# A change to a kernel

A Trainium2 kernel in raw Bass. Each change is traced through the code before it is run; then its result is given, and at the end why.

## The inputs

From the reference program:

~~~python
D_MODEL = 1024
BATCH = 1
SEQ = 256
DEPTH = 2
MIX_WIDTH = 2 * D_MODEL
HEAD_DIM = 128
HGRN_WIDTH = MIX_WIDTH // 2
NSA_WIDTH = MIX_WIDTH - HGRN_WIDTH
HGRN_HEADS = HGRN_WIDTH // HEAD_DIM
NSA_HEADS = NSA_WIDTH // HEAD_DIM
NSA_KV_GROUPS = 2
NSA_HEADS_PER_GROUP = NSA_HEADS // NSA_KV_GROUPS
KV_WIDTH = NSA_KV_GROUPS * HEAD_DIM
N_BRANCHES = 3
HGRN_CHUNK = 64
CMP_BLOCK = 32
CMP_STRIDE = 16
SEL_BLOCK = 64
N_SELECT = 16
WINDOW = 512
Q_BLOCK = 128
ROPE_THETA = 500000.0
ROT_DIM = HEAD_DIM // 4
NORM_EPS = 1e-6
FORCE_SCORE = 1e4
IN_SPLITS = (HGRN_WIDTH, HGRN_WIDTH, HGRN_WIDTH, HGRN_WIDTH,
             NSA_WIDTH, KV_WIDTH, KV_WIDTH, KV_WIDTH, KV_WIDTH, KV_WIDTH, KV_WIDTH,
             NSA_HEADS * N_BRANCHES, NSA_WIDTH)
IN_COLS = sum(IN_SPLITS)
CHUNK = 64
N_MEM = 256
EPS = 1e-6
NEG_INF = -1e30
RET_THETA = 10000.0
RET_HEADS = 4
RET_DK = 64
RET_DV = 128
MLA_HEADS = 8
MLA_Q_RANK = 256
MLA_KV_RANK = 128
MLA_NOPE = 64
MLA_ROPE = 32
MLA_DV = 64
def setup_inputs(seed=0):
    out = dict(first_inputs(seed))
    for name, value in second_inputs(seed + 1).items():
        if name != "x":
            out[name + "_2"] = value
    return out
def setup_inputs(seed=0):
    import zlib
    import numpy as np
    out = dict(_drawn_inputs(seed))
    spreads = {}
    factors = {'cmp_pos_k': 8.0,
     'cmp_b1_k': 8.0,
     'cmp_b1_v': 8.0,
     'mla_q_norm_2': 8.0,
     'mla_kv_norm_2': 5.565,
     'diff_lambda_2': 4.69}
    for name, (base, spread) in spreads.items():
        noise = np.random.default_rng([zlib.crc32(name.encode()), seed]).standard_normal(out[name].shape)
        drawn = base * np.exp(spread * noise) if base else spread * noise
        out[name] = __import__('jax').numpy.asarray(drawn.astype(out[name].dtype))
    for name, factor in factors.items():
        out[name] = (out[name] * factor).astype(out[name].dtype)
    return out
~~~

## The kernel

This version passes the check below. Parts that the changes do not touch are left out, as marked.

~~~python
import math
from contextlib import ExitStack
import numpy as np
import concourse.bass as bass
from concourse import mybir
F32 = mybir.dt.float32
F32R = mybir.dt.float32r
I32 = mybir.dt.int32
ALU = mybir.AluOpType
ACT = mybir.ActivationFunctionType
AX = mybir.AxisListType.X
P = 128
# ... lines 13 to 34 left out
    at = 0
# ... lines 36 to 49 left out
    end = np.arange(15) * 16 + 31
# ... lines 51 to 75 left out
CONSTS, COLS, FIXED = const_table()
# ... lines 77 to 81 left out
    def mark(self, sem, *names, by=1):
        self.count[sem.name] = self.count.get(sem.name, 0) + by
        for name in names:
            self.place[name] = (sem, self.count[sem.name])
        return sem, by
    def at(self, name):
        return self.place[name] if self.final else (None, 1)
    def last(self, sem):
        return sem, self.count[sem.name]
# ... lines 91 to 93 left out
    def wait_ge(self, sem, value):
        if sem is not None and self.seen.get(sem.name, 0) < value:
            self.seen[sem.name] = value
            self.eng.wait_ge(sem, value)
class Mute:
    def then_inc(self, sem, by):
        return self
    def wait_ge(self, sem, value):
        return self
# ... lines 103 to 109 left out
        self.prod = sem("s_prod")
        self.turned = sem("s_turned")
        self.attn = sem("s_attn")
# ... lines 113 to 120 left out
        self.vout = sem("s_vout")
        self.vstat = sem("s_vstat")
        self.vstep = sem("s_vstep")
# ... lines 124 to 136 left out
        self.i, self.ap, self.r, self.after = i, ap, r, after
# ... lines 138 to 140 left out
    def take(self):
        return Slot(*self.bufs.pop(0))
    def give(self, slot, *events):
        self.bufs.append((slot.i, slot.ap, slot.r, events))
class Piece:
    def __init__(self, i, src, k, n, cut):
        self.i, self.slot, self.src, self.k, self.n, self.cut = i, i % NRAW, src, k, n, cut
# ... lines 148 to 151 left out
        self.pairs, self.hi, self.lo = pairs, {}, {}
# ... lines 153 to 161 left out
def h3(ap, n):
    return ap.rearrange("p (h d) -> p h d", h=n)
def bc(ap, n):
    return ap.unsqueeze(2).to_broadcast([ap.shape[0], ap.shape[1], n])
# ... lines 166 to 173 left out
G_PRE, G_LB, G_F1, G_MIX, G_F2, G_CR, G_ON, G_BK, G_BV, G_QN, G_KN, G_PK, G_PV = (
    0, 16, 32, 64, 96, 128, 176, 178, 180, 182, 186, 192, 256)
TAB, TAB_LN = "exp_and_others", "natural_log_exp_and_others"
class Memory:
    def __init__(self, nc, ctx):
        def sb(name, shape, dt=F32):
            return ctx.enter_context(nc.sbuf_tensor(name, shape, dt))
# ... lines 181 to 188 left out
        self.swap = sb("swap", [P, 1024])
        self.gpost = sb("gpost", [P, 1024])
# ... lines 191 to 196 stand in the diff
        o, n = COLS[name]
# ... lines 198 to 204 stand in the diff
        if more == "align":
# ... lines 206 to 211 stand in the diff
        while live and plan.work < goal:
            step = next(side, "end")
            live = step != "end"
            if step == "rest":
                break
        yield
    yield from side
# ... lines 219 to 230 stand in the diff
        self.steps, self.work = [], 0
        self.U = Shelf([(m.units[:, i, :], m.units_r[:, i, :]) for i in range(NUNIT)])
        self.B = Shelf([(b[:, :], None) for b in m.banks])
        self.at = 0
        self.used, self.made, self.cuts = [], [], []
        self.n_split = self.n_ended = 0
        self.hold = True
        self.flip = 0
        self.n = 0
    def do(self, kind, **how):
        self.steps.append((kind, how))
# ... lines 242 to 265 left out
    def split_next(self, need=False):
# ... lines 267 to 284 left out
    def piece(self, src, k, n, cut=True):
# ... lines 286 to 292 left out
    def weight(self, w, r0, k, c0, n):
        per = min(k, PIECE // n)
        parts = []
        for k0 in range(0, k, per):
            some = min(per, k - k0)
            parts.append((k0, self.piece(rows(w, r0 + 128 * k0, some, c0, n), some, n)))
        return parts
# ... lines 300 to 303 left out
    def pairs(self, n):
        return Rows([(self.U.take(), self.U.take()) for _ in range(n)])
    def give_pairs(self, h, *events):
        for hi, lo in h.pairs:
            self.U.give(hi, *events)
            self.U.give(lo, *events)
# ... lines 310 to 316 left out
    def mm_tok(self, name, w, h, banks, k0=0, first=True, last=True):
        for pi, (kk0, p) in enumerate(w):
            for t in range(2):
                self.tok(name, p, t, banks[t], h, k0 + kk0, first and pi == 0, last and pi == len(w) - 1)
                yield 0
# ... lines 322 to 326 left out
        for pi, (k0, p) in enumerate(w):
# ... lines 328 to 342 left out
    def turn(self, name, src, need, dst, t, gains=None, scal=None, h=None):
# ... lines 344 to 357 left out
    def copy(self, name, need, dst, src, eng=None, after=()):
        self.do("copy", name=name, need=need, dst=dst, src=src, eng=eng or self.other(), after=after)
        return ("copied", name)
    def silu(self, name, need, dst, src, after=()):
        self.do("silu", name=name, need=need, dst=dst, src=src, after=after)
        return ("silu", name)
    def rope(self, name, need, src, dst, nh, hd, o, hf, tab, after=(), ready=()):
# ... lines 365 to 369 left out
    def scores(self, name, need, nh, L, of, steps, bias, scale):
        per = 512 // max(L, 128)
        u = self.U.take()
        p3 = u.ap[:, 0:nh * L].rearrange("p (h l) -> p h l", h=nh)
# ... lines 374 to 380 left out
        mx, sm = self.st(nh), self.st(nh)
        self.do("soft", name=name, nh=nh, p3=p3, mx=mx, sm=sm, scored=("scored", name, q))
        return u, p3, sm, ("soft", name)
    def turned(self, name, u, p3, nh, nkey, need, rows_=P):
        res = []
        for j in range(nkey):
            bank, w, eng = self.B.take(), self.U.take(), self.other()
            self.work += nh * rows_
            self.do("keys", name=name, j=j, nh=nh, p3=p3, need=need, rows_=rows_, bank=bank, dst=w, eng=eng)
            self.B.give(bank, ("keyed", name, j))
# ... lines 391 to 400 stand in the diff
    def head_rms(self, name, need, bank, nh, d, half=False):
        tmp = self.U.take()
        ss = self.st(nh)
# ... lines 404 to 408 left out
        ss = self.st(1)
# ... lines 410 to 412 left out
        tmp, made = row
        self.turn(name, tmp.ap, [made], None, t, gains=gains, h=h)
        self.U.give(tmp, ("turnp", name, 1))
class Seam:
    def __init__(self, plan, name, gain_order, yb=None, gsrc=None, half=False, norm=True):
        self.plan, self.name, self.yb, self.half, self.norm = plan, name, yb, half, norm
# ... lines 419 to 428 left out
    def turn(self, t):
        plan, name = self.plan, f"{self.name}.x{t}"
# ... lines 431 to 441 left out
            self.row[t] = plan.norm_a(f"{self.name}.n{t}", plan.xt[t].ap, [plan.x_made[t]])
# ... lines 443 to 451 stand in the diff
                    seam.turn_row0()
                if t:
# ... lines 454 to 461 stand in the diff
        seam.turn_row0()
    seam.turn(1)
# ... lines 464 to 466 left out
def make_plan(A, m, order):
    plan = Plan(A, m, order)
    U, B, do, st = plan.U, plan.B, plan.do, plan.st
    cst, gT = m.cst, m.gT
# ... lines 471 to 473 left out
    plan.xt = [U.take(), U.take()]
    plan.x_made = [("x_in",), ("x_in",)]
    plan.gp_used = None
# ... lines 477 to 484 left out
    bank = B.take()
# ... lines 486 to 500 left out
    def tables():
# ... lines 502 to 526 left out
        for tab, o, hf in (("ret", 0, 32), ("mla", 32, 16), ("dif", 48, 8)):
            for t in range(2):
# ... lines 529 to 534 stand in the diff
        def jobs():
            return [(f"{N}.kv{br}", plan.weight(w_in, 0, 8, c0, 512), [B.take(), B.take()])
                    for br, c0 in enumerate((5632, 6144))]
        made = []
        h = yield from begin(plan, seam, lambda: made.extend(jobs()) or made)
        early = [j[2] for j in made]
        def proj_tok(name, c0, n):
            banks = [[B.take()], [B.take()]]
            yield from plan.mm_tok(name, plan.weight(w_in, 0, 8, c0, n), h, banks)
            return [(banks[t][0], ("prod", name, t)) for t in range(2)]
        def proj_ch(name, c0, n):
# ... lines 546 to 551 stand in the diff
        for br in range(2):
            for t in range(2):
# ... lines 554 to 559 left out
                B.give(b, r)
# ... lines 561 to 571 stand in the diff
            for br in range(2):
                b = B.take()
                plan.work += 512
                do("k_turn", name=(N, br), ksrc=ksrc.ap, br=br, need=k_made, bank=b)
                c = plan.copy(f"{N}.kT{br}", [("k_turn", N, br)], kT.ap[:, br * 512:br * 512 + 512], b.ap,
                              after=kT.after)
# ... lines 578 to 585 stand in the diff
                rt = []
                for t, (b, pr) in enumerate((yield from proj_tok(f"{N}.q{g}", 4096 + 512 * g, 512))):
# ... lines 588 to 592 left out
                qrows.append((qs, rt))
# ... lines 594 to 610 stand in the diff
                posg = (G_PK if which == 0 else G_PV) + 32 * l
# ... lines 612 to 618 stand in the diff
                                   False)
# ... lines 620 to 642 left out
                if which == 0:
# ... lines 644 to 649 left out
                    plan.work += 30
# ... lines 651 to 666 stand in the diff
            plan.work += 3 * 8 * 256 + 512
# ... lines 668 to 671 left out
            do("gate_turn", name=N, src=u.ap, bank=b2, dst=both_gates)
            U.give(u, ("gate_turn", N))
# ... lines 674 to 694 stand in the diff
                    if br == 0:
                        krhs, k_need, bias = kcs[:, g * 16:g * 16 + 15], kc_made, cst(f"cmp{t}")
# ... lines 697 to 699 left out
                    q3 = h3(qT[g].ap, 4)
                    def of(hh, j, krhs=krhs, q3=q3, t=t):
# ... lines 702 to 744 stand in the diff
            tl, tc = U.take(), U.take()
# ... lines 746 to 772 left out
            yield from both(gate_f(), query())
            st_["qf", hg] = (q_, k_, bb, key[0], made_q[-1], ("key", H), ("log_key", H))
# ... lines 775 to 781 stand in the diff
                b = B.take()
# ... lines 783 to 787 left out
            def level(lev):
                R = U.take()
# ... lines 790 to 796 stand in the diff
                if li + depth < 8:
# ... lines 798 to 800 left out
                if lev == 128:
# ... lines 802 to 804 left out
                    a01x = plan.copy(f"{H}.a01", [("pairs", H, lev, 0)], a01.ap[:, 0:512], b.ap, "act", a01.after)
                    B.give(b, a01x)
                    U.give(R, ("pairs", H, lev, 0))
                else:
# ... lines 809 to 813 left out
                    old = lev
                    U.give(R, ("pairs", H, lev, 1))
# ... lines 816 to 868 stand in the diff
        N = f"{which}{l}"
        made = []
# ... lines 871 to 908 left out
        yb = [[B.take(), B.take()], [B.take(), B.take()]]
# ... lines 910 to 919 left out
        nxt = Seam(plan, f"{N}.y", gain_order, yb, A[f"{which}_norms_2"][l, 1:2, :], half=True, norm=norm)
        end = Rows(quads[4].pairs + quads[5].pairs)
# ... lines 922 to 927 left out
    def mixing(l, seam, mk):
        w_in = A["w_in_2"][l]
        N = f"m{l}"
        first_cols = ((1536, 416), (0, 512))
        made = []
# ... lines 933 to 945 left out
        def mla_in():
# ... lines 947 to 949 left out
            for t, (b, pr) in enumerate((yield from proj(1536, 416))):
                tmp = U.take()
                ss = st(2)
                M = f"{N}.l{t}"
# ... lines 954 to 970 left out
            for t in range(2):
# ... lines 972 to 974 left out
                for g in range(2):
                    M = f"{N}.qb{t}{g}"
# ... lines 977 to 1001 left out
            for what, src, dst in (("q", qs, qT), ("k", ks, kT)):
                for t in range(2):
                    for g in range(2):
                        b = B.take()
                        M = f"{N}.{what}T{t}{g}"
# ... lines 1007 to 1015 left out
        def mla():
# ... lines 1017 to 1020 left out
            def group(g):
                for t in range(2):
                    L = P * (t + 1)
                    M = f"{N}.a{g}{t}"
                    def of(i, j, t=t, L=L):
                        return (h3(qT[g].ap[0:96, :], 4)[:, i, t * P:t * P + P], h3(kT[g].ap[0:96, :], 4)[:, i, 0:L])
# ... lines 1027 to 1044 left out
        def diff():
# ... lines 1046 to 1077 left out
            def tile(t):
# ... lines 1079 to 1081 left out
                    def of(i, j, jj=jj):
                        return (h3(qT.ap[64 * jj:64 * jj + 64, :], 4)[:, i, t * P:t * P + P],
                                h3(kT.ap[64 * jj:64 * jj + 64, :], 4)[:, i, 0:L])
# ... lines 1085 to 1088 left out
                D = f"{N}.dd{t}"
# ... lines 1090 to 1162 left out
        g_made = [[], [], []]
# ... lines 1164 to 1192 left out
        acc = [U.take(), U.take()]
# ... lines 1194 to 1223 left out
        sT = plan.pairs(2)
# ... lines 1225 to 1228 left out
    def out_proj(name, wd, sT, turn, gsrc):
        yb = [[B.take(), B.take()], [B.take(), B.take()]]
        nxt = Seam(plan, name, gain_order, yb, gsrc)
# ... lines 1232 to 1239 stand in the diff
        N = f"k{l}"
        mm_ = [U.take(), U.take()]
# ... lines 1242 to 1250 left out
        kT, vv, k_made, v_made = kv
# ... lines 1252 to 1274 left out
        N = f"x{l}"
        seam.turn(1)
        kT, vv, k_made, v_made = kv
# ... lines 1278 to 1280 left out
        for _ in range(4):
# ... lines 1282 to 1291 left out
        qT = [U.take(), U.take()]
        q_made = [[], []]
# ... lines 1294 to 1309 left out
            def of(i, j, t=t):
                k = 2 * i + j
                return quad(qT[k // 4].ap)[:, k % 4, t * P:t * P + P], quad(kT[k // 4].ap)[:, k % 4, :]
# ... lines 1313 to 1315 left out
        for u_ in (*qT, *kT):
# ... lines 1317 to 1345 left out
    seam = Seam(plan, "in", gain_order)
    seam.turn(0)
    for l in range(2):
        seam = drive(first_layer(l, seam))
    do("load_swap", which=1, used=[("decay", "a1.h1")])
    for l in range(2):
        seam = drive(ffn(l, seam, "ffn1"))
        kv = ([], [], [], [])
        mk = mem_kv(l, kv)
        seam = drive(mixing(l, seam, mk))
        seam = drive(cross(l, seam, mk, kv))
        seam = drive(ffn(l, seam, "ffn2", norm=l == 0))
# ... lines 1358 to 1360 left out
def tensor_program(pe, m, s, ev, steps):
    hold, at, mark = Held(pe), ev.at, ev.mark
# ... lines 1363 to 1414 left out
    def turn(name, q, src, need, bank, **_):
        for n in (*need, *bank.after):
            hold.wait_ge(*at(n))
        for i in range(4):
            k = 4 * q + i
            turned = pe.transpose(bank.ap[:, i * P:i * P + P], src[:, k * P:k * P + P], ident)
        turned.then_inc(*mark(s.turned, ("turnp", name, q)))
    def scores(name, need, q, n, L, of, steps, bank, **_):
        for e in (*need, *bank.after):
            hold.wait_ge(*at(e))
        for i in range(n):
            for j in range(steps):
                left, right = of(q + i, j)
                score = pe.matmul(bank.ap[:, i * L:i * L + L], left, right, start=j == 0, stop=j == steps - 1,
                                  skip_group_check=True)
        score.then_inc(*mark(s.attn, ("scores", name, q)))
    def keys(name, j, nh, p3, need, rows_, bank, **_):
        for n in (*need, *bank.after):
            hold.wait_ge(*at(n))
# ... lines 1434 to 1447 stand in the diff
            hold.wait_ge(*at(n))
        for t in range(2):
            for g in range(2):
                i = (2 * br + t) * 256 + g * P
                turned = pe.transpose(bank.ap[:, g * 256 + t * P:g * 256 + t * P + P], ksrc[:, i:i + P], ident)
        turned.then_inc(*mark(s.turned, ("k_turn", *name)))
    def cmp_1(name, p, half, e4, bank, **_):
# ... lines 1455 to 1462 left out
        product.then_inc(*mark(s.prod, ("wdone", p.i), *([("cmp_1", name)] if half else [])))
# ... lines 1464 to 1509 left out
    def same(name, t, need, k_, q_, bank, **_):
# ... lines 1511 to 1515 left out
        score.then_inc(*mark(s.attn, ("pairs", name, 0, t)))
    def across(name, R, bank, **_):
# ... lines 1518 to 1522 left out
        for i in range(4):
            score = pe.matmul(bank.ap[:, i * P:i * P + P], r3[:, i, 0:P], r3[:, i, P:256], start=True, stop=True,
                              skip_group_check=True)
        score.then_inc(*mark(s.attn, ("pairs", name, 128, 0)))
    def within(name, lev, t, R, bank, **_):
# ... lines 1528 to 1532 left out
        for i in range(4):
# ... lines 1534 to 1544 stand in the diff
            product = pe.matmul(bank.ap[:, i * P:i * P + P], AT[:, i * P:i * P + P], vh[t][:, c0:c0 + P], start=t == 0,
                                stop=True, skip_group_check=True)
        product.then_inc(*mark(s.attn, ("hgrn_v", name, t)))
    def latent_turn(name, src, bank, **_):
# ... lines 1549 to 1551 left out
        for i in range(3):
            turned = pe.transpose(bank.ap[:, i * P:i * P + P], src[:, i * P:i * P + P], ident)
        turned.then_inc(*mark(s.turned, ("latent_turn", name)))
    def mla_q(name, p, need, qaT, t, g, bank, **_):
# ... lines 1556 to 1562 left out
        product.then_inc(*mark(s.prod, ("mla_q", name), *([("wdone", p.i)] if t and g else [])))
# ... lines 1564 to 1617 left out
    hold, at, mark, last = Held(act), ev.at, ev.mark, ev.last
# ... lines 1619 to 1624 left out
    def turn(name, q, bank, dst, t, scal, eng, **_):
        if eng == "act":
            hold.wait_ge(*at(("turnp", name, q)))
            for n in dst.after:
                hold.wait_ge(*at(n))
            if scal is not None:
                hold.wait_ge(*at(("gT",)))
            act.activation(seen(dst.ap, t), quad(bank.ap), ACT.Copy, scale=1.0 if scal is None else scal).then_inc(
                *mark(s.acopy, ("turned", name, q)))
# ... lines 1634 to 1639 left out
    def copy(name, need, dst, src, eng, after, **_):
        if eng == "act":
            for n in (*need, *after):
                hold.wait_ge(*at(n))
            act.activation(dst, src, ACT.Copy).then_inc(*mark(s.acopy, ("copied", name)))
    def silu(name, need, dst, src, after, **_):
        for n in (*need, *after):
            hold.wait_ge(*at(n))
        act.activation(dst, src, ACT.Tanh, bias=0.0, scale=0.5).then_inc(*mark(s.gate, ("tanh", name)))
    def gates(name, need, dst, src, after=(), **_):
# ... lines 1650 to 1652 left out
        act.activation(dst, src, ACT.Tanh, bias=0.0, scale=0.5).then_inc(*mark(s.gate, ("gates", *name)))
# ... lines 1654 to 1769 left out
def vector_program(dve, m, s, ev, steps):
    hold, at, mark, last = Held(dve), ev.at, ev.mark, ev.last
    gT = m.gT
# ... lines 1773 to 1776 left out
        dve.tensor_copy(gT[:, 192:320], bank.ap[:, 192:320]).then_inc(*mark(s.vout, ("gT",)))
# ... lines 1778 to 1781 left out
    def turn(name, q, bank, dst, t, gains, eng, **_):
        if eng == "dve":
            hold.wait_ge(*at(("turnp", name, q)))
            for n in dst.after:
                hold.wait_ge(*at(n))
            if gains is not None:
                hold.wait_ge(*at(("gT",)))
                dve.tensor_tensor(seen(dst.ap, t), quad(bank.ap), bc(gains[:, 4 * q:4 * q + 4], P), ALU.mult).then_inc(
                    *mark(s.vout, ("turned", name, q)))
            else:
                dve.tensor_copy(seen(dst.ap, t), quad(bank.ap)).then_inc(*mark(s.vout, ("turned", name, q)))
# ... lines 1793 to 1797 left out
    def copy(name, need, dst, src, eng, after, **_):
        if eng == "dve":
            for n in (*need, *after):
                hold.wait_ge(*at(n))
            dve.tensor_copy(dst, src).then_inc(*mark(s.vout, ("copied", name)))
    def silu(name, dst, src, **_):
        hold.wait_ge(*at(("tanh", name)))
        dve.scalar_tensor_tensor(out=dst, in0=dst, scalar=1.0, in1=src, op0=ALU.add, op1=ALU.mult).then_inc(
            *mark(s.vout, ("silu", name)))
# ... lines 1807 to 1956 left out
    def cmp_rows(name, src, e4, posg, need, after, **_):
        for n in (*need, *after):
            hold.wait_ge(*at(n))
        for g in range(2):
            blocks = src[:, g * 256:g * 256 + 256].rearrange("p (n l) -> p l n", l=16)
            for half in range(2):
                done = dve.tensor_tensor(e4[:, 16 * half:16 * half + 16, g, :], blocks[:, :, half:half + 15],
                                         bc(gT[:, posg + 16 * half:posg + 16 * half + 16], 15), ALU.add)
        done.then_inc(*mark(s.vout, ("cmp_rows", name)))
    def cmp_turn(name, bank, bias, hb, **_):
        hold.wait_ge(*at(("cmp_turn", name)))
        hold.wait_ge(*at(("gT",)))
        dve.tensor_scalar(hb, bank.ap[:, 0:30], bias, None, ALU.add).then_inc(*mark(s.vout, ("cmp_bias", name)))
# ... lines 1970 to 1972 left out
    def gate_turn(name, bank, dst, **_):
# ... lines 1974 to 2006 stand in the diff
        for n in k_.after:
            hold.wait_ge(*at(n))
        dve.scalar_tensor_tensor(out=k_.ap[:, sl], in0=bank.ap, scalar=0.0, in1=tl.ap[:, sl], op0=ALU.max,
                                 op1=ALU.add).then_inc(*mark(s.vout, ("softplus_f", name, q)))
# ... lines 2011 to 2014 left out
    def bounded(name, phase, k_, tl, tc, bounds, **_):
        lnlb, ln1m = bounds
        if phase == 0:
            hold.wait_ge(*at(("bounds", 3)))
            hold.wait_ge(*at(("softplus_f", name, 1)))
            dve.tensor_tensor(h3(k_.ap, 4), h3(k_.ap, 4), bc(ln1m, 256), ALU.subtract).then_inc(
                *mark(s.vout, ("sp_bounded", name)))
            hold.wait_ge(*at(("logf", name, 1)))
            dve.tensor_tensor(h3(tc.ap, 4), h3(tc.ap, 4), bc(ln1m, 256), ALU.add).then_inc(*mark(s.vstep))
# ... lines 2024 to 2033 left out
            dve.tensor_tensor(tc.ap, tc.ap, tl.ap, ALU.add).then_inc(*mark(s.vout, ("bounded", name)))
# ... lines 2035 to 2089 left out
        dve.tensor_tensor(cs, cs, bank.ap, ALU.mult).then_inc(*mark(s.vout, ("hgrn_out", name, t)))
# ... lines 2091 to 2173 left out
    def branch(name, need, gate, bank, acc, tmp, after, old, **_):
        for n in (*need, *after):
            hold.wait_ge(*at(n))
        if tmp is None:
            dve.scalar_tensor_tensor(out=acc, in0=gate, scalar=1.0, in1=bank.ap, op0=ALU.add, op1=ALU.mult).then_inc(
                *mark(s.vout, ("gated", *name), ("branch", *name)))
        else:
            dve.scalar_tensor_tensor(out=tmp, in0=gate, scalar=1.0, in1=bank.ap, op0=ALU.add, op1=ALU.mult).then_inc(
                *mark(s.vout, ("gated", *name)))
            hold.wait_ge(*last(s.vout))
            hold.wait_ge(*at(old))
            dve.tensor_tensor(acc, acc, tmp, ALU.add).then_inc(*mark(s.vout, ("branch", *name)))
    def normed(name, need, sm, p3, L, **_):
        hold.wait_ge(*at(need))
        dve.reciprocal(sm, sm).then_inc(*mark(s.vstep))
        hold.wait_ge(*last(s.vstep))
        dve.tensor_tensor(p3, p3, bc(sm, L), ALU.mult).then_inc(*mark(s.vout, ("normed", name)))
# ... lines 2191 to 2197 stand in the diff
    tiles["lambda"] = lambda_
    for kind, how in steps:
# ... lines 2200 to 2202 left out
    hold, at, mark = Held(pool), ev.at, ev.mark
# ... lines 2204 to 2216 left out
    def copy(name, need, dst, src, eng, after, **_):
        if eng == "pool":
            for n in (*need, *after):
                hold.wait_ge(*at(n))
            pool.tensor_copy(dst, src).then_inc(*mark(s.pstep, ("copied", name)))
# ... lines 2222 to 2242 left out
    hold, at, mark = Held(sp), ev.at, ev.mark
# ... lines 2244 to 2277 left out
        c0 = FIXED + 1024 * which
# ... lines 2279 to 2297 left out
        order, _ = make_plan(A, m, None)
        _, steps = make_plan(A, m, order)
# ... lines 2300 to 2342 left out
~~~

## The check

Each version is built for the chip and then run in the instruction-level simulator with its race detector on. The run must end, and the outputs must be finite and agree with the reference within bounds. A version can fail by a data race, a semaphore race, a deadlock, NaN or inf, wrong values, a read of memory that it has not written, or a refusal by the build. The simulator fills memory that was never written with NaN and refuses most reads of bytes that still belong to an earlier tile.

## Change 1, to the kernel above

~~~diff
--- before.py
+++ after.py
@@ -191,6 +191,7 @@
         self.stat = sb("stat", [P, NSTAT])
         self.gT = sb("gT", [P, 320])
         self.halfs = sb("halfs", [P, 16])
+        self.short_keys = sb("short_keys", [P, 288])
         self.ropes = sb("ropes", [P, 2, 224])
         self.banks = [ctx.enter_context(nc.psum_tensor(f"bank{i}", [P, 512], F32)) for i in range(8)]
     def cst(self, name):
@@ -198,7 +199,7 @@
         return self.consts[:, o:o + n]
     def gain(self, c, n=8):
         return self.gT[:, c:c + n]
-def weave(plan, main, side, us):
+def weave(plan, main, side, us=None):
     live = True
     step = None
     for more in main:
@@ -206,6 +207,10 @@
             while live and step == 0:
                 step = next(side, "end")
                 live = step != "end"
+            yield
+            continue
+        if more == "stuck":
+            assert live and next(side, "end") != "end"
             yield
             continue
         goal = plan.work + (us if more is None else more) * 2400
@@ -219,12 +224,17 @@
 def both(*gens):
     gens = list(gens)
     while gens:
+        went = False
         for g in list(gens):
             more = next(g, "end")
             if more == "end":
                 gens.remove(g)
-            else:
+                went = True
+            elif more != "stuck":
+                went = True
                 yield more
+        if not went:
+            yield "stuck"
 class Plan:
     def __init__(self, A, m, order):
         self.A, self.m, self.order = A, m, order
@@ -391,10 +401,11 @@
             res.append((w, h3(w.ap[0:rows_, 0:nh * P], nh), ("keyed", name, j)))
         self.U.give(u, ("turnk", name, nkey - 1))
         return res
-    def pv(self, name, res, nh, of, vd, need):
-        bank = self.B.take()
+    def pv(self, name, res, nh, of, vd, need, bank=None, first=True, last=True):
+        bank = bank or self.B.take()
         self.work += 4 * nh * len(res) * vd
-        self.do("pv", name=name, res=[(w3, made) for _, w3, made in res], nh=nh, of=of, vd=vd, need=need, bank=bank)
+        self.do("pv", name=name, res=[(w3, made) for _, w3, made in res], nh=nh, of=of, vd=vd, need=need, bank=bank,
+                first=first, last=last)
         for w, _, _ in res:
             self.U.give(w, ("pv", name))
         return bank, ("pv", name)
@@ -443,9 +454,11 @@
         if t:
             plan.hold = False
             plan.pump()
-def tail(plan, seam, ws, mid=None, first=False):
+def tail(plan, seam, ws, first=False, before=None):
     for t in range(2):
         for wi, (w, k0, h) in enumerate(ws):
+            if before and (t, wi) in before:
+                before[t, wi]()
             for pi, (kk0, p) in enumerate(w):
                 end = wi == len(ws) - 1 and pi == len(w) - 1
                 if t and end and seam.norm:
@@ -454,8 +467,8 @@
                     plan.hold = end
                 plan.tok(seam.name, p, t, seam.yb[t], h, k0 + kk0, first and wi == 0 and pi == 0, end)
         if t == 0:
-            if mid:
-                mid()
+            if before and "mid" in before:
+                before["mid"]()
             seam.turn(0)
 def begin(plan, seam, make_jobs):
     if seam.h is None:
@@ -529,6 +542,7 @@
                 yield 0
                 do("rope_table", key=(tab, t), ang=ang, t=t, o=o, hf=hf, tab=ROPE[tab, t])
         U.give(ang, ("rope_table", "dif", 1))
+    short_free = []
     def first_layer(l, seam):
         w_in, w_out = A["w_in"][l], A["w_out"][l]
         N = f"a{l}"
@@ -546,6 +560,7 @@
             banks = [B.take() for _ in range(n // 256)]
             yield from plan.mm_ch(name, plan.weight(w_in, 0, 8, c0, n), h, banks)
             return [(b, ("prod", name, q)) for q, b in enumerate(banks)]
+        st_ = {}
         kT, vv = U.take(), U.take()
         k_made, v_made = [], []
         ksrc = U.take()
@@ -561,11 +576,7 @@
                 v_made.append(c)
                 k_made.append(r)
             yield
-        cc = U.take()
-        for q, (b, pr) in enumerate((yield from proj_ch(f"{N}.c", 5120, 512))):
-            cc_made = plan.copy(f"{N}.cc{q}", [pr], cc.ap[:, q * 512:q * 512 + 512], b.ap, "dve", cc.after)
-            B.give(b, cc_made)
-        qT = [U.take(), U.take()]
+        qT = []
         q_made = [None, None]
         kT_made = []
         def k_turn():
@@ -578,8 +589,14 @@
                 B.give(b, c)
                 kT_made.append(c)
             U.give(ksrc, ("k_turn", N, 1))
-        def q_side():
-            k_turn()
+        cc_made = []
+        def cmp_proj():
+            st_["cc"] = cc = U.take()
+            for q, (b, pr) in enumerate((yield from proj_ch(f"{N}.c", 5120, 512))):
+                c = plan.copy(f"{N}.cc{q}", [pr], cc.ap[:, q * 512:q * 512 + 512], b.ap, "dve", cc.after)
+                B.give(b, c)
+            cc_made.append(c)
+        def q_proj():
             qrows = []
             for g in range(2):
                 qs = U.take()
@@ -594,17 +611,19 @@
                 if g:
                     q_turn(0, *qrows[0])
             yield from gate_proj()
-            yield from nz_proj(0)
             q_turn(1, *qrows[1])
         def q_turn(g, qs, rt):
+            qT.append(U.take())
             q_made[g] = []
             for t in range(2):
                 q_made[g] += plan.turn(f"{N}.qT{g}{t}", qs.ap[:, t * 512:t * 512 + 512], [rt[t]], [qT[g]], t)
             U.give(qs, ("turnp", f"{N}.qT{g}1", 0))
-        kcm = U.take()
-        kcs, vcs = kcm.ap[:, 0:32], kcm.ap[:, 64:320]
+        kcs, vcs = m.short_keys[:, 0:32], m.short_keys[:, 32:288]
         kc_made = []
         def compress():
+            while not cc_made:
+                yield "stuck"
+            cc, cc_end = st_["cc"], cc_made[0]
             for which in range(2):
                 C = f"{N}.cmp{which}"
                 w1, w2 = (A["cmp_w1_k"][l], A["cmp_w2_k"][l]) if which == 0 else (A["cmp_w1_v"][l], A["cmp_w2_v"][l])
@@ -612,7 +631,7 @@
                 e = U.take()
                 e4 = e.ap[:, 0:960].rearrange("p (l g n) -> p l g n", l=32, g=2)
                 do("cmp_rows", name=C, src=cc.ap[:, which * 512:which * 512 + 512], e4=e4, posg=posg,
-                   need=[cc_made, ("gT",)], after=e.after)
+                   need=[cc_end, ("gT",)], after=e.after)
                 b = B.take()
                 for half in range(2):
                     p = plan.piece(w1[2048 * half:2048 * half + 2048, :].rearrange("(l d) n -> d l n", d=P), 16, P,
@@ -651,16 +670,16 @@
                     do("kc_turn", name=C, src=kr.ap, need=r, bank=b)
                     U.give(kr, ("kc_turn", C))
                     c = plan.copy(f"{C}.kc", [("kc_turn", C)], kcs.rearrange("p (g n) -> p g n", g=2)[:, :, 0:15],
-                                  b.ap[:, 0:32].rearrange("p (g n) -> p g n", g=2)[:, :, 0:15], "dve", kcm.after)
+                                  b.ap[:, 0:32].rearrange("p (g n) -> p g n", g=2)[:, :, 0:15], "dve", short_free)
                 else:
-                    c = plan.copy(f"{C}.vc", [("cmp_2", C)], vcs[0:15, :], b.ap[0:15, 0:256], "dve", kcm.after)
+                    c = plan.copy(f"{C}.vc", [("cmp_2", C)], vcs[0:15, :], b.ap[0:15, 0:256], "dve", short_free)
                 B.give(b, c)
                 kc_made.append(c)
             U.give(cc, ("cmp_rows", f"{N}.cmp1"))
         both_gates = st(48)
         gates = [both_gates[:, 0:24], both_gates[:, 24:48]]
-        nz = [U.take(), U.take()]
-        g_made, nz_made = ("gates_scaled", N), [[], []]
+        nz = []
+        g_made, nz_made = ("gates_scaled", N), {}
         def gate_proj():
             ((_, p),) = plan.weight(w_in, 0, 8, 6656, 24)
             b, u, b2 = B.take(), U.take(), B.take()
@@ -674,21 +693,19 @@
             B.give(b2, g_made)
             yield
         def nz_proj(c):
+            if c == 0:
+                nz.extend([U.take(), U.take()])
             for t, (b, pr) in enumerate((yield from proj_tok(f"{N}.z{c}", 6680 + 512 * c, 512))):
                 s = plan.silu(f"{N}.nz{c}{t}", [pr], nz[t].ap[:, 512 * c:512 * c + 512], b.ap, nz[t].after)
                 B.give(b, s)
-                nz_made[t].append(s)
+                nz_made[c, t] = s
             yield
-        yield from weave(plan, compress(), q_side(), 9.0)
-        cat_n = nz
-        cat_made = [[], []]
-        accs = U.take()
+        cat_made = {}
         ends = []
         def nsa(g):
-            acc = accs.ap[:, 512 * g:512 * g + 512]
-            c = None
+            while q_made[g] is None or len(kc_made) < 2:
+                yield "stuck"
             for t in range(2):
-                old = c
                 for br in range(3):
                     S_ = f"{N}.s{g}{t}{br}"
                     L = 15 if br == 0 else (t + 1) * P
@@ -702,43 +719,46 @@
                         return q3[:, hh, t * P:t * P + P], krhs
                     u, p3, sm, soft = plan.scores(S_, [*q_made[g], *k_need], 4, L, of, 1, bias, P ** -0.5)
                     yield
-                    res = plan.turned(S_, u, p3, 4, 1 if br == 0 else t + 1, [soft], 15 if br == 0 else P)
+                    do("nsa_gate", name=S_, need=[soft, g_made], sm=sm, gsel=h3(gates[t], 8)[:, 4 * g:4 * g + 4, br],
+                       p3=p3, L=L, some=br > 0)
+                    res = plan.turned(S_, u, p3, 4, 1 if br == 0 else t + 1, [("gated_p", S_)], 15 if br == 0 else P)
                     yield
                     def vf(j, hh, br=br):
                         if br == 0:
                             return vcs[0:15, g * P:g * P + P]
                         i = 2 * (br - 1) + j
                         return vv.ap[:, i * 256 + g * P:i * 256 + g * P + P]
-                    b, pr = plan.pv(S_, res, 4, vf, P, [*v_made, *kc_made])
-                    do("nsa_out", name=S_, need=[soft, g_made], product=pr, sm=sm,
-                       gsel=h3(gates[t], 8)[:, 4 * g:4 * g + 4, br], bank=b, acc=acc, first=br == 0, old=old,
-                       after=accs.after)
-                    B.give(b, ("nsa_out", S_))
-                    old = ("nsa_out", S_)
+                    acc, pr = plan.pv(S_, res, 4, vf, P, [*v_made, *kc_made], None if br == 0 else acc, br == 0, br == 2)
                     yield
+                while (g, t) not in nz_made:
+                    yield "stuck"
                 c = ("cat", N, g, t)
-                do("nsa_cat", name=c, need=[old, *nz_made[t]], dst=cat_n[t].ap[:, g * 512:g * 512 + 512], acc=acc)
-                cat_made[t].append(c)
+                do("nsa_cat", name=c, need=[pr, nz_made[g, t]], dst=nz[t].ap[:, g * 512:g * 512 + 512], bank=acc)
+                B.give(acc, c)
+                cat_made[g, t] = c
             U.give(qT[g], pr)
             ends.append(pr)
-        cat_h_made = [[], []]
-        st_ = {}
-        def hgrn_proj():
-            vh, sz = [U.take(), U.take()], [U.take(), U.take()]
-            vt, zt = [[], []], [[], []]
-            for c in range(2):
-                for t, (b, pr) in enumerate((yield from proj_tok(f"{N}.hv{c}", 2048 + 512 * c, 512))):
-                    s = plan.copy(f"{N}.hv{c}{t}", [pr], vh[t].ap[:, c * 512:c * 512 + 512], b.ap, after=vh[t].after)
-                    B.give(b, s)
-                    vt[t].append(s)
-                yield
-            for c in range(2):
-                for t, (b, pr) in enumerate((yield from proj_tok(f"{N}.hz{c}", 3072 + 512 * c, 512))):
-                    s = plan.silu(f"{N}.hz{c}{t}", [pr], sz[t].ap[:, c * 512:c * 512 + 512], b.ap, sz[t].after)
-                    B.give(b, s)
-                    zt[t].append(s)
-                yield
-            st_["v"], st_["z"] = (vh, vt), (sz, zt)
+            if len(ends) == 2:
+                for u_ in (kT, vv):
+                    U.give(u_, *ends)
+                short_free[:] = ends
+        cat_h_made = {}
+        def hgrn_v(hg):
+            vh = U.take()
+            made = []
+            for t, (b, pr) in enumerate((yield from proj_tok(f"{N}.hv{hg}", 2048 + 512 * hg, 512))):
+                made.append(plan.copy(f"{N}.hv{hg}{t}", [pr], vh.ap[:, t * 512:t * 512 + 512], b.ap, after=vh.after))
+                B.give(b, made[-1])
+            st_["v", hg] = vh, made
+            yield
+        def hgrn_z(hg):
+            sz = U.take()
+            made = []
+            for t, (b, pr) in enumerate((yield from proj_tok(f"{N}.hz{hg}", 3072 + 512 * hg, 512))):
+                made.append(plan.silu(f"{N}.hz{hg}{t}", [pr], sz.ap[:, t * 512:t * 512 + 512], b.ap, sz.after))
+                B.give(b, made[-1])
+            st_["z", hg] = sz, made
+            yield
         def hgrn_qf(hg):
             H = f"{N}.h{hg}"
             k_, bb = U.take(), U.take()
@@ -775,7 +795,6 @@
         def hgrn_heads(hg):
             H = f"{N}.h{hg}"
             q_, sp, bb, kk, qx, kx, bx = st_["qf", hg]
-            (vh, vt), (sz, zt) = st_["v"], st_["z"]
             aa, a01 = U.take(), U.take()
             AT = [aa.ap[:, 0:512], aa.ap[:, 512:1024]]
             for t in range(2):
@@ -790,7 +809,7 @@
                 do("level", name=H, lev=lev, R=R, bb=bb, sp=sp, q_=q_, bx=bx, qx=qx)
                 return lev, R
             levels = (128, 64, 32, 16, 8, 4, 2, 1)
-            depth = 1 + hg
+            depth = 1
             coming = [level(lev) for lev in levels[:depth]]
             old = 0
             for li in range(8):
@@ -816,53 +835,83 @@
             U.give(q_, ("level_q", H, 1))
             U.give(sp, ("from_k", H, 1))
             U.give(bb, ("from_k", H, 1), ("from_q", H, 1))
+            while ("v", hg) not in st_ or ("z", hg) not in st_:
+                yield "stuck"
+            (vh, vt), (sz, zt) = st_["v", hg], st_["z", hg]
             for t in range(2):
                 b = B.take()
                 plan.work += (8 if t else 4) * 512
-                do("hgrn_v", name=H, t=t, hg=hg, AT=AT[t], a01=a01.ap, vh=[v.ap for v in vh], bank=b,
-                   need=[*vt[t], *(vt[0] if t else ()), ("attn", H, 1, t), *([a01x] if t else [])])
+                do("hgrn_v", name=H, t=t, AT=AT[t], a01=a01.ap, vh=[vh.ap[:, 0:512], vh.ap[:, 512:1024]], bank=b,
+                   need=[vt[t], *(vt[0:1] if t else ()), ("attn", H, 1, t), *([a01x] if t else [])])
                 ss, r = plan.head_rms(f"{H}.o{t}", [("hgrn_v", H, t)], b, 4, P, half=True)
-                do("hgrn_out", name=H, t=t, need=[r, *zt[t]], product=("hgrn_v", H, t), ss=ss, bank=b,
-                   cs=sz[t].ap[:, hg * 512:hg * 512 + 512])
+                do("hgrn_out", name=H, t=t, need=[r, zt[t]], product=("hgrn_v", H, t), ss=ss, bank=b,
+                   cs=sz.ap[:, t * 512:t * 512 + 512])
                 B.give(b, ("hgrn_out", H, t))
-                cat_h_made[t].append(("hgrn_out", H, t))
+                cat_h_made[hg, t] = ("hgrn_out", H, t)
                 yield
             U.give(aa, ("hgrn_v", H, 1))
             U.give(a01, ("hgrn_v", H, 1))
-            if hg == 1:
-                for t in range(2):
-                    U.give(vh[t], ("hgrn_v", H, 1))
-        def proj_all():
+            U.give(vh, ("hgrn_v", H, 1))
+            st_["done", hg] = True
+        def recurrence():
+            yield from hgrn_heads(0)
+            while ("qf", 1) not in st_:
+                yield "stuck"
+            yield from hgrn_heads(1)
+        def projections():
+            yield from cmp_proj()
+            k_turn()
+            yield from q_proj()
+            yield from hgrn_v(0)
+            yield from hgrn_z(0)
+            while ("done", 0) not in st_:
+                yield "rest"
+            yield from hgrn_qf(1)
+            yield from nz_proj(0)
             yield from nz_proj(1)
-            yield from hgrn_proj()
-        streams = [nsa(0), nsa(1)] + ([tables()] if l == 0 else [])
-        yield from weave(plan, both(*streams), proj_all(), 1.6)
-        for u_ in (kT, vv, kcm):
-            U.give(u_, *ends)
-        U.give(accs, *cat_made[0], *cat_made[1])
+            yield from hgrn_v(1)
+            yield from hgrn_z(1)
+            plan.give_pairs(h, ("prod", f"{N}.hz1", 1))
+        def turn_h(hg, t):
+            plan.turn(f"{N}.hT{hg}{t}", st_["z", hg][0].ap[:, t * 512:t * 512 + 512], [cat_h_made[hg, t]], None, t,
+                      scal=gT[:, G_ON + l:G_ON + l + 1], h=h_T[hg])
+            if t:
+                U.give(st_["z", hg][0], ("turnp", f"{N}.hT{hg}1", 0))
+        def turn_n(g):
+            n_T.append(plan.pairs(1))
+            for t in range(2):
+                plan.turn(f"{N}.nT{g}{t}", nz[t].ap[:, g * 512:g * 512 + 512], [cat_made[g, t]], None, t, h=n_T[g])
+                if g:
+                    U.give(nz[t], ("turnp", f"{N}.nT{g}{t}", 0))
+        h_T, n_T = [], []
+        yb = []
+        def out_early():
+            while len(cat_made) < 4:
+                yield "rest"
+            h_T.append(plan.pairs(1))
+            for t in range(2):
+                turn_h(0, t)
+            yb.extend([[B.take(), B.take()], [B.take(), B.take()]])
+            yield from plan.mm_tok(f"{N}.oh0", plan.weight(w_out, 0, 4, 0, 1024), h_T[0], yb, last=False)
+            plan.give_pairs(h_T[0], ("prod", f"{N}.oh0", 1))
+            turn_n(0)
+            yield from plan.mm_tok(f"{N}.on0", plan.weight(w_out, 1024, 4, 0, 1024), n_T[0], yb, first=False,
+                                   last=False)
+            plan.give_pairs(n_T[0], ("prod", f"{N}.on0", 1))
+            turn_n(1)
+        def fill():
+            yield from projections()
+            yield from out_early()
         yield from hgrn_qf(0)
-        yield from weave(plan, hgrn_heads(0), hgrn_qf(1), 2.5)
-        plan.give_pairs(h, ("prod", f"{N}.h1.f", 1), ("prod", f"{N}.h1.q", 1))
-        n_T = plan.pairs(2)
-        for t in range(2):
-            plan.turn(f"{N}.nT{t}", cat_n[t].ap, cat_made[t], None, t, h=n_T)
-            U.give(cat_n[t], ("turnp", f"{N}.nT{t}", 1))
-        yb = [[B.take(), B.take()], [B.take(), B.take()]]
-        def out_n():
-            for q in range(2):
-                yield from plan.mm_tok(f"{N}.on{q}", plan.weight(w_out, 1024 + 512 * q, 4, 0, 1024), n_T, yb, k0=4 * q,
-                                       first=q == 0, last=False)
-        yield from weave(plan, hgrn_heads(1), out_n(), 2.0)
-        plan.give_pairs(n_T, ("prod", f"{N}.on1", 1))
-        h_T = plan.pairs(2)
-        cat_h = st_["z"][0]
-        def turn_h(t):
-            plan.turn(f"{N}.hT{t}", cat_h[t].ap, cat_h_made[t], None, t, scal=gT[:, G_ON + l:G_ON + l + 1], h=h_T)
-            U.give(cat_h[t], ("turnp", f"{N}.hT{t}", 1))
-        turn_h(0)
+        streams = [compress(), nsa(0), nsa(1), recurrence()] + ([tables()] if l == 0 else [])
+        yield from weave(plan, both(*streams), fill(), 2.0)
+        h_T.append(plan.pairs(1))
         nxt = Seam(plan, f"{N}.y", gain_order, yb, A["post_norm"][l:l + 1, :])
-        tail(plan, nxt, [(plan.weight(w_out, 512 * q, 4, 0, 1024), 4 * q, h_T) for q in range(2)], lambda: turn_h(1))
-        plan.give_pairs(h_T, ("prod", nxt.name, 1))
+        tail(plan, nxt, [(plan.weight(w_out, 1536, 4, 0, 1024), 0, n_T[1]),
+                         (plan.weight(w_out, 512, 4, 0, 1024), 0, h_T[1])],
+             before={(0, 1): lambda: turn_h(1, 0), (1, 0): lambda: turn_h(1, 1)})
+        plan.give_pairs(n_T[1], ("prod", nxt.name, 1))
+        plan.give_pairs(h_T[1], ("prod", nxt.name, 1))
         return nxt
     def ffn(l, seam, which, norm=True):
         w13, w2 = A[f"{which}_w13_2"][l], A[f"{which}_w2_2"][l]
@@ -1232,8 +1281,8 @@
         turn(0)
         plan.hold = False
         plan.pump()
-        tail(plan, nxt, [(plan.weight(wd, 512 * q, 4, 0, 1024), 4 * q, sT) for q in range(2)], lambda: turn(1),
-             first=True)
+        tail(plan, nxt, [(plan.weight(wd, 512 * q, 4, 0, 1024), 4 * q, sT) for q in range(2)], first=True,
+             before={"mid": lambda: turn(1)})
         plan.give_pairs(sT, ("prod", name, 1))
         return nxt
     def mem_kv(l, kv):
@@ -1434,14 +1483,14 @@
         for i in range(nh):
             turned = pe.transpose(bank.ap[0:rows_, i * P:i * P + P], p3[:, i, j * P:j * P + rows_], ident)
         turned.then_inc(*mark(s.turned, ("turnk", name, j)))
-    def pv(name, res, nh, of, vd, need, bank, **_):
+    def pv(name, res, nh, of, vd, need, bank, first, last, **_):
         for n in (*need, *bank.after):
             hold.wait_ge(*at(n))
         for i in range(nh):
             for j, (w3, made) in enumerate(res):
                 hold.wait_ge(*at(made))
-                product = pe.matmul(bank.ap[:, i * vd:i * vd + vd], w3[:, i, :], of(j, i), start=j == 0,
-                                    stop=j == len(res) - 1, skip_group_check=True)
+                product = pe.matmul(bank.ap[:, i * vd:i * vd + vd], w3[:, i, :], of(j, i),
+                                    start=first and j == 0, stop=last and j == len(res) - 1, skip_group_check=True)
         product.then_inc(*mark(s.attn, ("pv", name)))
     def k_turn(name, ksrc, br, need, bank, **_):
         for n in (*need, *bank.after):
@@ -1534,11 +1583,11 @@
             score = pe.matmul(bank.ap[:, i * P:i * P + P], r3[:, i, t * P:t * P + P], r3[:, i, t * P:t * P + P],
                               start=True, stop=True, skip_group_check=True)
         score.then_inc(*mark(s.attn, ("pairs", name, lev, t)))
-    def hgrn_v(name, t, hg, AT, a01, vh, bank, need, **_):
+    def hgrn_v(name, t, AT, a01, vh, bank, need, **_):
         for n in (*need, *bank.after):
             hold.wait_ge(*at(n))
         for i in range(4):
-            c0 = hg * 512 + i * P
+            c0 = i * P
             if t:
                 pe.matmul(bank.ap[:, i * P:i * P + P], a01[:, i * P:i * P + P], vh[0][:, c0:c0 + P], start=True,
                           stop=False, skip_group_check=True)
@@ -1974,33 +2023,21 @@
         hold.wait_ge(*at(("gate_turn", name)))
         dve.tensor_scalar(dst, bank.ap[:, 0:48], 0.25, 0.25, ALU.mult, ALU.add).then_inc(
             *mark(s.vout, ("gates_scaled", name)))
-    def nsa_out(name, need, product, sm, gsel, bank, acc, first, old, after, **_):
+    def nsa_gate(name, need, sm, gsel, p3, L, some, **_):
         hold.wait_ge(*at(need[0]))
-        dve.tensor_scalar(sm, sm, 1e-30, None, ALU.max).then_inc(*mark(s.vstep))
-        hold.wait_ge(*last(s.vstep))
+        if not some:
+            dve.tensor_scalar(sm, sm, 1e-30, None, ALU.max).then_inc(*mark(s.vstep))
+            hold.wait_ge(*last(s.vstep))
         dve.reciprocal(sm, sm).then_inc(*mark(s.vstep))
         hold.wait_ge(*last(s.vstep))
         hold.wait_ge(*at(need[1]))
         dve.tensor_tensor(sm, sm, gsel, ALU.mult).then_inc(*mark(s.vstep))
         hold.wait_ge(*last(s.vstep))
-        hold.wait_ge(*at(product))
-        if old:
-            hold.wait_ge(*at(old))
-        for n in after:
-            hold.wait_ge(*at(n))
-        if first:
-            dve.tensor_tensor(h3(acc, 4), h3(bank.ap, 4), bc(sm, P), ALU.mult).then_inc(
-                *mark(s.vout, ("nsa_out", name)))
-        else:
-            for hh in range(4):
-                a1 = acc[:, hh * P:hh * P + P]
-                done = dve.scalar_tensor_tensor(out=a1, in0=bank.ap[:, hh * P:hh * P + P], scalar=sm[:, hh:hh + 1],
-                                                in1=a1, op0=ALU.mult, op1=ALU.add)
-            done.then_inc(*mark(s.vout, ("nsa_out", name)))
-    def nsa_cat(name, need, dst, acc, **_):
+        dve.tensor_tensor(p3, p3, bc(sm, L), ALU.mult).then_inc(*mark(s.vout, ("gated_p", name)))
+    def nsa_cat(name, need, dst, bank, **_):
         for n in need:
             hold.wait_ge(*at(n))
-        dve.tensor_tensor(dst, acc, dst, ALU.mult).then_inc(*mark(s.vout, name))
+        dve.tensor_tensor(dst, bank.ap, dst, ALU.mult).then_inc(*mark(s.vout, name))
     def forget(name, q, bank, k_, tl, tc, **_):
         sl = slice(q * 512, q * 512 + 512)
         hold.wait_ge(*at(("softplus", name, q)))
@@ -2191,7 +2228,7 @@
     tiles = dict(setup=setup, split=split, turn=turn, turn_split=turn_split, copy=copy, silu=silu, rope=rope,
                  scores=scores, soft=soft, keys=keys, head_rms=head_rms, norm=norm, post=post, bounds=bounds,
                  angles=angles, rope_table=rope_table, cmp_rows=cmp_rows, cmp_turn=cmp_turn, half=half,
-                 gate_turn=gate_turn, nsa_out=nsa_out, nsa_cat=nsa_cat, forget=forget, bounded=bounded,
+                 gate_turn=gate_turn, nsa_gate=nsa_gate, nsa_cat=nsa_cat, forget=forget, bounded=bounded,
                  decay=decay, log_key=log_key, same=same, level=level, within=within, hgrn_out=hgrn_out, glu=glu, glu_split=glu_split,
                  latent=latent, latent_turn=latent_turn, mla_out=mla_out, diff_mix=diff_mix, diff_out=diff_out,
                  ret_scores=ret_scores, ret_out=ret_out, branch=branch, normed=normed)
~~~

### Trace

**Step 1. Hunks in order.**
- Memory: new SBUF tensor `short_keys` [P, 288] F32, 1152 bytes per partition.
- `weave`, `both`: a "stuck" signal passes from the main streams to the side stream.
- `Plan.pv` and PE `pv`: optional `bank`, flags `first`/`last`; one PSUM bank is now kept over three branches.
- `tail`: `mid` becomes a dict `before`; `out_proj` is adapted to it.
- `short_free = []` is created in `make_plan`, outside `first_layer`.
- `first_layer`: projections become generators; `cc`, `qT`, `nz` are taken later; `kcs`, `vcs` move into `m.short_keys`; copies into them get `after=short_free`.
- `nsa`: a new `nsa_gate` scales the probabilities, `nsa_cat` reads the bank, `short_free[:] = ends` ends it, and `accs` goes.
- hgrn: `vh`, `sz` per head group; output projection in four pieces, `h_T`, `n_T`, `yb`.
- DVE: `nsa_out` is replaced by `nsa_gate`; the table is updated.

**Step 2. `short_keys` and its contents.** `kcs = m.short_keys[:, 0:32]` and `vcs = m.short_keys[:, 32:288]`: 32 + 256 = 288 columns, in bounds. Writers are the `.kc` copy (15 columns of each 16) and the `.vc` copy (`vcs[0:15, :]`). Readers take `kcs[:, g * 16:g * 16 + 15]` and `vcs[0:15, g * P:g * P + P]`, exactly the written bytes. Both layers use the same tensor, so the second layer's copies must wait for the first layer's readers; that is the purpose of `short_free`. The full SBUF total cannot be formed from the printed lines.

**Step 3. `weave` and `both`.** Can the plan stall? `compress` is "stuck" until `cmp_proj` appends to `cc_made`; the side stream runs that first. `recurrence` needs `("v", 0)` and `("z", 0)`, which `projections` produces before its first "rest". The rest lasts until `("done", 0)`, and `hgrn_heads(0)` sets it without needing anything later. Then `hgrn_qf(1)` and `nz_proj` release `recurrence` and `nsa`. `out_early` rests until four `cat_made` entries exist, and these come from `nsa` with nothing missing. No cycle among the generators appears in the printed lines. Whether slots or banks run out at `pop(0)` depends on `NUNIT` and left-out lines.

**Step 4. The PSUM bank over three branches.** The new matmul is `start=first and j == 0, stop=last and j == len(res) - 1`, inside `for i in range(nh)`. Four heads share one bank, columns `i * 128`. Branch 0 has one `j`, `first` true: i=0 starts, clears the bank's bits and sets columns 0-127; i=1 starts, clears the whole bank's bits again, and sets 128-255; i=2 and i=3 do likewise. The Trainium skill's PSUM page states that a `first_mm` matmul clears the bits of the whole 2 KiB bank on the quadrants it writes, not merely its own columns. After branch 0 only columns 384-511 have set bits. Branch 1 has `first=False`: heads 0, 1, 2 find clear bits at j=0 and overwrite, so their compressed branch is lost; head 3 accumulates. Branch 2 has no start, and all bits are set, so it adds. In the old code each head's group ended before the next head's start, so clearing was harmless. This is a wrong-values fault, if execution gets that far.

**Step 5. `nsa_gate`.** It waits for `soft`, takes reciprocals with a `vstep` wait after each, waits for the gates, and scales `p3` by `bc(sm, L)`. `keys` now needs `("gated_p", S_)`, so the transpose follows the scaling. For br=0 the 1e-30 clamp remains; for br>0 the diagonal key keeps the sum positive. Each DVE read-after-write has its wait. `nsa_cat` has one PSUM input, `bank.ap`, and one SBUF input, `dst`, which is legal for VectorE. It waits for `pr` of the last branch and for `nz_made[g, t]`, and PE queue order covers the earlier branches. `B.give(acc, c)` releases the bank after that read. Closed.

**Step 6. What does `after=short_free` hold when instructions are issued?** The call is `plan.copy(f"{C}.kc", ..., "dve", short_free)`. `copy` runs `self.do("copy", ..., after=after)`, and `do` runs `self.steps.append((kind, how))`. Nothing copies the list, so the step stores a reference to the one list object of `make_plan`.

The engine programs run after planning: `_, steps = make_plan(A, m, order)` finishes, then `for kind, how in steps` issues. So the contents that count are those at the end of planning.

- Layer 0 plans its `.kc` and `.vc` copies while the list is empty.
- At the end of layer 0's `nsa`, `if len(ends) == 2: short_free[:] = ends` changes that same object in place, to the two last `("pv", "a0.s…")` events.
- Layer 1 plans its copies with the same object. At its end the slice assignment runs again and leaves the two last `("pv", "a1.s…")` events.

All four copy steps therefore see layer 1's events.

**Step 7. Following the wait.** DVE's `copy` with `eng == "dve"` does `for n in (*need, *after): hold.wait_ge(*at(n))`. `at` returns `self.place[name] if self.final`: in the final pass the semaphore is `s.attn` with its count at the last `pv` of layer a1. `Held.wait_ge` skips only when `seen` already reaches that value, which cannot hold this early in DVE's queue. So DVE, at `a0.cmp0.kc`, waits for `s_attn` to reach a count that includes every layer-0 `scores` and `pv` plus those of layer 1.

On PE, `scores` for `a0.s000` needs `kc_made`, whose events are the `("copied", …)` marks of the `.kc` and `.vc` copies, which DVE has not issued. PE stops there and the later increments of `s.attn` never come. Layer a1's own copies wait for a1's own `pv` in the same way. The cycle depends on no timing.

Does another list share this pattern? `Slot.after` is the tuple `events` from `give`, which is not changed later. Only `short_free` is altered after being stored.

**Step 8. Remaining places.** `hgrn_v` drops `hg` and indexes `vh[t][:, c0:c0 + P]` with `c0 = i * P` into 512-wide halves: in bounds. `hgrn_out` writes `sz` half t, and `turn_h` reads the same half after `cat_h_made[hg, t]`. In `tail`, `turn_h(1, 0)` runs before the t=0, wi=1 matmuls and `turn_h(1, 1)` before all of wi=0 of t=1, so `h_T[1]` is filled in time. W_out rows 0, 1024, 1536 and 512 are each covered once; the first, `oh0`, keeps `first` at its default of true, and the others pass or default to false. The quad count taken by `plan.turn` for `pairs(1)` stands in left-out lines.

**Step 9. Weighing.** Two faults stand: the aliased `short_free`, which makes layer 0's copies wait on layer 1's products, and the bank-wide clearing in `pv`. The first is certain on every schedule and stops the run before any branch-0 sum is used; the second would show only in finished outputs. The forecast is that the run does not end.

Verdict before the run: it deadlocks (chance of passing: 3 in 100).

### Result

The version deadlocked.

~~~text
DeadlockException: Deadlock detected!
simulate(): machine quiescent with 46 timeline(s) still parked — deadlock:
  core 0 I-108: parked on SemWait { wait: SyncWait { sync_type: semaphore, id: 100, ant_name: Some("s_prod"), wait_mode: sem_ge_imm, wait_value: Some(45), wait_reg: None }, receive_overhead_ns: 0 }
  core 0 I-1271: parked on SemWait { wait: SyncWait { sync_type: semaphore, id: 127, ant_name: Some("s_slot3"), wait_mode: sem_ge_imm, wait_value: Some(64), wait_reg: None }, receive_overhead_ns: 4 }
  core 0 I-16800: parked on SemWait { wait: SyncWait { sync_type: semaphore, id: 102, ant_name: Some("s_attn"), wait_mode: sem_ge_imm, wait_value: Some(129), wait_reg: None }, receive_overhead_ns: 11 }
  core 0 I-4051: parked on SemWait { wait: SyncWait { sync_type: semaphore, id: 111, ant_name: Some("s_vout"), wait_mode: sem_ge_imm, wait_value: Some(58), wait_reg: None }, receive_overhead_ns: 29 }
[cut]
~~~

## Trying a fix

Steps 6 and 7 found it: `s_attn` 129 exceeds the 66 increments of layer a0 (28 from `nsa`, 38 from hgrn), so the wait reaches into a1. Each copy step needs its own snapshot of `short_free`. Step 4's bank-clearing starts in `pv` are mended as well.

~~~diff
--- before.py
+++ after.py
@@ -671,7 +671,9 @@
                     U.give(kr, ("kc_turn", C))
                     c = plan.copy(f"{C}.kc", [("kc_turn", C)], kcs.rearrange("p (g n) -> p g n", g=2)[:, :, 0:15],
-                                  b.ap[:, 0:32].rearrange("p (g n) -> p g n", g=2)[:, :, 0:15], "dve", short_free)
+                                  b.ap[:, 0:32].rearrange("p (g n) -> p g n", g=2)[:, :, 0:15], "dve",
+                                  tuple(short_free))
                 else:
-                    c = plan.copy(f"{C}.vc", [("cmp_2", C)], vcs[0:15, :], b.ap[0:15, 0:256], "dve", short_free)
+                    c = plan.copy(f"{C}.vc", [("cmp_2", C)], vcs[0:15, :], b.ap[0:15, 0:256], "dve",
+                                  tuple(short_free))
                 B.give(b, c)
                 kc_made.append(c)
@@ -1491,5 +1493,6 @@
                 hold.wait_ge(*at(made))
                 product = pe.matmul(bank.ap[:, i * vd:i * vd + vd], w3[:, i, :], of(j, i),
-                                    start=first and j == 0, stop=last and j == len(res) - 1, skip_group_check=True)
+                                    start=first and i == 0 and j == 0, stop=last and j == len(res) - 1,
+                                    skip_group_check=True)
         product.then_inc(*mark(s.attn, ("pv", name)))
     def k_turn(name, ksrc, br, need, bank, **_):
~~~

Layer 0's snapshot is empty; layer 1's holds layer 0's last `pv` events, so no copy waits on its own readers. In `pv` one start clears the bank; the other heads overwrite clear bits on disjoint columns and later branches add. That also changes the start flags of the other `pv` callers, harmless if each takes a fresh bank. The remaining risk is another fault in left-out lines, hidden by the early stop. Chance of passing: 85 in 100.

The patched version passed the check.

The run confirms that the patched version ends with right values; it was not run on a chip. The patch cures the cycle, adds no order beyond the reuse of `short_keys`, and gives up nothing of the change. The `pv` hunk was not tested alone, so the run does not prove it was needed. The counts 28 and 38 rest partly on left-out lines, such as those that step `q` in `scores`.

## Why change 1 failed

The rule comes from the code: a deferred step keeps a reference to its `after` list, and the engine programs read it only when planning is over. Before the change the copies passed `kcm.after`, a tuple fixed when the slot was given. Real semaphore waits form the cycle, so a chip would hang too (not run). In `pv`, each head's group used to end before the next head's start, so clearing the whole bank's bits lost nothing.

The trace in hindsight. Steps 6 and 7 decided it. Step 7's "PE stops there" is too exact: DVE's `cmp_rows` for `a0.cmp1` is queued behind the held `.kc` copy, and PE's `cmp_1` on those rows is planned before the `scores` of `a0.s000`, so PE probably stops no later than that `cmp_1` (its waits are left out); the cycle is the same. The result settles that the run stops on a semaphore cycle. Step 4's fault stood in the failing version and is gone from the patched version; no run shows its wrong values, but the Trainium skill's page on PSUM supports the clearing. Step 5's positive sum for `br>0` rests on the left-out `soft`; step 3's slots and step 8's quad count rest on left-out lines.

To carry over. When a planner stores a list of events in a deferred step and later refills that list in place, check which contents the step sees at issue. Here each layer's copies saw the last layer's events.
